# A change to a kernel

A Trainium2 kernel in raw Bass. Each change is traced through the code before it is run; then its result is given, and at the end why.

## The inputs

From the reference program:

~~~python
D_MODEL = 1024
BATCH = 1
SEQ = 512
DEPTH = 1
CHUNK = 64
QBLK = 128
N_MIXERS = 4
N_MEM = 256
ATT_HEADS = 16
ATT_HD = D_MODEL // ATT_HEADS
ML_HEADS = 4
ML_DK = D_MODEL // 2 // ML_HEADS
ML_DV = D_MODEL // ML_HEADS
GLA_HEADS = 4
GLA_DK = D_MODEL // 2 // GLA_HEADS
GLA_DV = D_MODEL // GLA_HEADS
GLA_RANK = 16
GLA_TAU = 16.0
XA_HEADS = 4
XA_HD = D_MODEL // XA_HEADS
D_FF = 2816
CONV_W = 3
DN_ALPHA = (2.0 * DEPTH) ** 0.25
DN_BETA = (8.0 * DEPTH) ** -0.25
LN_EPS = 1e-5
RMS_EPS = 1e-6
FOX_F_BIAS = 2.0
ML_F_BIAS = 3.0
SB_IN = 3 * D_MODEL
FOX_IN = 3 * D_MODEL + ATT_HEADS
ML_WIDTHS = [ML_HEADS * ML_DK, ML_HEADS * ML_DK, ML_HEADS * ML_DV, ML_HEADS * ML_DV, ML_HEADS, ML_HEADS]
GLA_WIDTHS = [GLA_HEADS * GLA_DK, GLA_HEADS * GLA_DK, GLA_HEADS * GLA_DV, GLA_HEADS * GLA_DV, GLA_RANK]
F32 = jnp.float32
DEPTH_2 = 2
N_A = DEPTH_2 // 2
N_B = DEPTH_2 - N_A
EPS = 1e-6
D_FF_2 = ((8 * D_MODEL + 3 * 256 - 1) // (3 * 256)) * 256
SSM_EXPAND = 2
CONV_W_2 = 4
def setup_inputs(seed=0):
    out = dict(first_inputs(seed))
    for name, value in second_inputs(seed + 1).items():
        if name != "x":
            out[name + "_2"] = value
    return out
def setup_inputs(seed=0):
    import zlib
    import numpy as np
    out = dict(_drawn_inputs(seed))
    spreads = {}
    factors = {'ffn_conv_b': 3.667, 'cmp_pos_k_2': 7.18}
    for name, (base, spread) in spreads.items():
        noise = np.random.default_rng([zlib.crc32(name.encode()), seed]).standard_normal(out[name].shape)
        drawn = base * np.exp(spread * noise) if base else spread * noise
        out[name] = __import__('jax').numpy.asarray(drawn.astype(out[name].dtype))
    for name, factor in factors.items():
        out[name] = (out[name] * factor).astype(out[name].dtype)
    return out
~~~

## The kernel

This version passes the check below. Parts that the changes do not touch are left out, as marked.

~~~python
from contextlib import ExitStack, contextmanager
import numpy as np
import concourse.bass as bass
from concourse import mybir
F32 = mybir.dt.float32
F32R = mybir.dt.float32r
BF16 = mybir.dt.bfloat16
ALU = mybir.AluOpType
ACT = mybir.ActivationFunctionType
AX = mybir.AxisListType
P = 128
SEQ, D = 512, 1024
TB = SEQ // P
KC = D // P
# ... lines 15 to 21 left out
HD, ROT = 64, 16
KV, QG = 4, 4
N_CMP, CMP = 31, 32
ALPHA = 2.0 ** 0.25
NEG = -1.0e30
LN_EPS = 1e-5
SOFTPLUS_MAX = 40.0
class Turns:
    def __init__(self):
        self.seen, self.turn, self.step = {}, None, {}
    def __call__(self, sem, n=1):
        self.seen[sem.name] = self.seen.get(sem.name, 0) + n
# ... lines 34 to 40 left out
    def loop(self, eng, count, steps):
        before = dict(self.seen)
        self.step = {s.name: n for s, n in steps.items()}
        with eng.Fori(0, count) as turn:
            self.turn = turn
            yield turn
            self.turn = None
        grown = {k: v - before.get(k, 0) for k, v in self.seen.items() if v != before.get(k, 0)}
        assert grown == {k: v for k, v in self.step.items() if v}, f"a turn waits for {grown}, given {self.step}"
        for k, v in grown.items():
            self.seen[k] = before.get(k, 0) + v * count
        self.step = {}
# ... lines 53 to 69 left out
    for half in range(2):
# ... lines 71 to 78 left out
def rotary_tables():
    half = ROT // 2
# ... lines 81 to 90 left out
def compressed_masks():
    t = np.arange(SEQ).reshape(TB, P).T[:, :, None]
    c = np.arange(CMP)[None, None, :]
    mask = np.where((16 * c + 31 <= t) & (c < N_CMP), 0.0, NEG).astype(np.float32)
    same = (np.arange(P)[:, None] // CMP == np.arange(4)[None, :]).astype(np.float32)
    return np.concatenate([mask.reshape(P, TB * CMP), same], axis=1)
def param_rows(a):
# ... lines 98 to 109 left out
    for tile, entries in enumerate(plan):
        row = 0
        for name, src in entries:
            yield tile, row, name, src
            row += src.shape[0]
# ... lines 115 to 121 stand in the diff
DONE0 = 1
PAIRS0 = 2
TURNED0 = 4
# ... lines 125 to 127 left out
def build(nc, a, out):
    ctx = ExitStack()
    def sem(name):
        return ctx.enter_context(nc.semaphore(name))
    LINE = 512
    top = [33 * LINE]
    def place(name, shape, dt=F32, at=None):
        size = int(np.prod(shape[1:])) * (2 if dt == BF16 else 4)
        offset = top[0] if at is None else at
        if at is None:
            top[0] += -(-size // 32) * 32
        return nc.alloc_sbuf_tensor_at(name, shape, dt, offset=offset)
# ... lines 140 to 143 left out
    acth = place("acth", [P, KC, SEQ], F32R)
    actl = place("actl", [P, KC, SEQ], F32R)
    h = place("h", [P, TB, D])
    ident = place("ident", [P, P])
    ident_b = place("ident_b", [P, P], BF16)
# ... lines 149 to 157 stand in the diff
    causal6 = place("causal6", [P, 6 * P])
    COLS = top[0]
    cols = place("cols", [P, 4 * P])
# ... lines 161 to 166 left out
    c_silu = place("c_silu", [P, KC])
    modv = place("modv", [P, N_MOD])
    gains = place("gains", [P, 5, KC])
# ... lines 170 to 175 stand in the diff
    arena_end = 229368
    assert ARENA + 2 * FC * SEQ * 4 <= arena_end, (ARENA, arena_end)
    hid_h = place("hid_h", [P, FC, SEQ], F32R, at=ARENA)
    hid_l = place("hid_l", [P, FC, SEQ], F32R, at=ARENA + FC * SEQ * 4)
    o = ARENA
# ... lines 181 to 193 stand in the diff
    mraw = place("mraw", [P, 2, KC, 256], at=o); o += 16384
    macc = place("macc", [P, 6, 256], at=o); o += 6144
    macc2 = place("macc2", [P, 2, 256], at=o); o += 2048
# ... lines 197 to 201 left out
    gate_diag = place("gate_diag", [P, KC, P], at=WIDE)
# ... lines 203 to 287 left out
    T_STRIPS = {3: 0, 2: 512, 0: 896, 1: 1024}
# ... lines 289 to 292 left out
    ps = ctx.enter_context(nc.psum_tensor("ps", [P, 8, 512], F32))
# ... lines 294 to 297 left out
    bank_free = sem("bank_free")
    params = sem("params")
# ... lines 300 to 307 left out
    set_up = sem("set_up")
    dve_step = sem("dve_step")
    act_step = sem("act_step")
    h_sum = sem("h_sum")
    norm_moments = sem("norm_moments")
    norm_root = sem("norm_root")
    moments = sem("moments")
# ... lines 315 to 321 stand in the diff
    sp_ready = sem("sp_ready")
    logw_ready = sem("logw_ready")
    w_ready = sem("w_ready")
    o_ready = sem("o_ready")
    o_free = sem("o_free")
# ... lines 327 to 424 left out
    C_SCB, C_SNORM = 216, 240
# ... lines 426 to 428 left out
    def feature_units(w, c0):
        v = w.rearrange("(k p) c -> p k c", p=P)
        return lambda i: v[:, :, bass.ds(c0 + 256 * i, 256)]
# ... lines 432 to 440 stand in the diff
    def _(sp_q):
        turns = Turns()
        parity = [0]
# ... lines 444 to 450 left out
        def feature_loads(pairs, w, c0):
            with turns.loop(sp_q, pairs, {unit_ready: 2}) as i:
                for u in range(2):
                    load(feature_units(w, c0)(2 * i + u))
        def token_loads(halves, w, c0, kc=KC):
            units = -(-kc // 4)
            with turns.loop(sp_q, halves, {unit_ready: units}) as i:
# ... lines 458 to 513 left out
    def _(pe):
        turns = Turns()
# ... lines 516 to 576 left out
        def mod_columns(units):
            for u in range(units):
                pe.wait_ge(mod_acc, MODS + turns(mod_acc))
                for j in range(2):
                    last = nc.tensor.matmul(ps[:, 6, 2 * u + j:2 * u + j + 1], macc[:, u, P * j:P * j + P], ones_c[:],
                                            start=True, stop=True, skip_group_check=True)
            last.then_inc(mod_cols, 1)
        def to_features(src, blocks=TB, chunks=KC, ready=None):
            for t in range(blocks):
                if ready is not None:
# ... lines 587 to 590 left out
                for j in range(chunks // 4):
                    pe.wait_ge(turned_free, turns(turned_free))
                    bank = 4 + (t * (chunks // 4) + j) % 4
                    for c in range(4):
                        last = nc.tensor.transpose(ps[:, bank, P * c:P * c + P],
# ... lines 596 to 640 stand in the diff
            def head_scores(hd):
                for t in range(TB):
                    bank = 2 * (hd % 2) + t // 2
                    if t % 2 == 0 and hd >= 2:
                        pe.wait_ge(probs, 4 * (hd - 1))
                    for c in range(2):
                        last = nc.tensor.matmul(ps[:, bank, MEM * (t % 2):MEM * (t % 2) + MEM],
                                                qx[:, 2 * hd + c, P * t:P * t + P], kx[:, 2 * hd + c, :],
                                                start=t % 2 == 0 and c == 0, stop=c == 1, skip_group_check=True)
# ... lines 650 to 772 left out
        def compressed_weights():
            for side in range(2):
                half = slice(HD * side, HD * side + HD)
                for tb in range(TB):
                    for c in range(KC):
                        c0 = CMP * (KC * (tb % 2) + c)
# ... lines 779 to 790 left out
        def nsa_attention():
            def job_scores(n, g):
                hd, w = query_head(n), n % 2
                for tb in T_STRIPS:
                    if n:
                        pe.wait_ge(n_exps, turns(n_exps))
                    for part, k in enumerate((kdup_l, kdup_h)):
                        nc.tensor.matmul(ps[:, tb, 0:P * tb + P], q_st[:, hd, P * tb:P * tb + P],
                                         k[:, KV * w + g, 0:P * tb + P], start=part == 0, stop=False,
                                         skip_group_check=True)
                    nc.tensor.matmul(ps[:, tb, P * tb:P * tb + P], ident_b[:], causal_b[:], start=False, stop=True,
                                     skip_group_check=True).then_inc(n_scores, 1)
            def job_outputs(n):
                hd, w, pair = query_head(n), n % 2, n // 4
# ... lines 805 to 815 left out
            with turns.loop(pe, KV, {q_in[0]: 64, q_in[1]: 64, v_in: 2, n_exps: 32, n_diag: 8, n_lo: 24,
# ... lines 817 to 819 left out
                for n in range(2 * QG):
# ... lines 821 to 836 left out
                    for r, blocks in enumerate(ROUNDS):
                        if r == 2:
                            pe.wait_ge(n_lo, turns.turn * 24 + turns.seen.get("n_lo", 0) + 1)
                        for b, (sb, tb) in enumerate(blocks):
                            off = T_STRIPS[tb] + P * sb
# ... lines 842 to 855 left out
        def dt_and_sums():
# ... lines 857 to 874 left out
            for t in range(2):
                last = nc.tensor.matmul(ps[:, 5, P:P + SSM_H], ones, dta[:, t, :], start=t == 0, stop=t == 1,
                                        skip_group_check=True)
            last.then_inc(acs_ready, 1)
        def scan():
            segs = [(0, 0, 256), (1, 256, 128), (2, 384, 256), (3, 640, 128)]
            def sum_rows(hd):
                bank = 6 + hd % 2
                for ch in range(2):
                    for b in range(2):
                        last = nc.tensor.matmul(ps[:, bank, 256 * ch + P * b:256 * ch + 256],
                                                dtag[:, 2 * ch + b, hd:hd + 1].to_broadcast([P, P]),
                                                causal6[:, 0:256 - P * b], start=ch == 0 and b == 0, stop=b == 1,
                                                skip_group_check=True)
                last.then_inc(acs_rows, 1)
            pe.wait_ge(acs_out, 1)
            with turns.loop(pe, SSM_G, {group_in: 3, heads_staged: 2, xdt_ready: 1, cb_out: 1, decay_arg: 8, mixed: 8,
# ... lines 892 to 894 left out
                for ch in range(2):
                    for b in range(2):
                        nc.tensor.matmul(ps[:, 6 + ch, 256 * b:256 * b + 256 - P * b],
                                         bst[:, 256 * ch + P * b:256 * ch + P * b + P],
                                         cst[:, 256 * ch + P * b:256 * ch + 256], start=b == 0, stop=True,
                                         skip_group_check=True)
# ... lines 901 to 910 left out
                for hd in range(HPG):
                    pe.wait_ge(mixed, turns(mixed))
                    w = decay[:, hd % 2, :]
                    for t in range(TB):
                        for b in range(t % 2 + 1):
                            key, off, _ = segs[t - t % 2 + b]
                            q0 = off + (P * (t % 2) if b == 0 else 0)
                            last = nc.tensor.matmul(ps[:, t, 64 * hd:64 * hd + 64], w[:, q0:q0 + P],
                                                    xdt[:, key, 64 * hd:64 * hd + 64],
                                                    start=hd == 0 and b == 0, stop=b == t % 2,
                                                    skip_group_check=True)
# ... lines 922 to 935 left out
        feature_pairs(4, acth, actl, mods=QK_MODS)
        token_pairs(2, acth, actl, mods=4)
# ... lines 938 to 944 left out
        token_pairs(2, acth, actl, mods=4, free=h_sum)
# ... lines 946 to 948 left out
        feature_pairs(2, acth, actl, mods=4)
        cross_attention()
        token_pairs(2, acth, actl, mods=4, free=h_sum)
# ... lines 952 to 959 left out
        feature_pairs(4, acth, actl, free=conv_done, after=turn_chunks, extra=tok_steps)
        feature_pairs(1, acth, actl, free=conv_done, after=turn_chunks, extra=tok_steps)
        feature_pairs(1, acth, actl, free=conv_done)
# ... lines 963 to 989 left out
        token_pairs(2, acth, actl, free=branch_out)
# ... lines 991 to 993 left out
    def _(act):
        turns = Turns()
        def split(slot):
            act.wait_ge(raw_full[slot], turns(raw_full[slot], 16))
            nc.scalar.activation(whi[:, slot, :], raw[:, slot, :], ACT.Copy).then_inc(hi_ready, 1)
        PAIR = {marks: 4, raw_full[0]: 16, raw_full[1]: 16}
        def feature_copies(pairs, dst, scale=1.0, n=SEQ):
            with turns.loop(act, pairs, PAIR) as i:
                for u in range(2):
                    for j in range(2):
                        act.wait_ge(marks, turns(marks))
                        nc.scalar.activation(dst[:, 4 * i + 2 * u + j, 0:n], ps[:, 2 * u + j, 0:n], ACT.Copy,
                                             scale=scale).then_inc(bank_free, 1)
# ... lines 1007 to 1021 left out
        def modulated_block(hi, t, gain, shift, chunks=KC):
            for j in range(chunks // 4):
# ... lines 1024 to 1029 left out
                else:
                    act.wait_ge(turned_free, TURNED0 + turns(turned_free) - 2)
                    for c in range(4):
                        cc = 4 * j + c
                        last = nc.scalar.activation(temporary[:, P * c:P * c + P],
                                                    ps[:, 4 + r % 4, P * c:P * c + P], ACT.Identity,
                                                    scale=gain(cc), bias=shift(cc) if shift else 0.0)
                    last.then_inc(act_step, 1)
                    act.wait_ge(act_step, turns(act_step))
                nc.scalar.activation(hi[:, 4 * j:4 * j + 4, P * t:P * t + P],
                                     temporary.rearrange("p (c q) -> p c q", c=4), ACT.Copy).then_inc(turned_hi, 1)
# ... lines 1041 to 1043 left out
        def norm_rows(t):
            act.wait_ge(norm_root, turns(norm_root))
            nc.scalar.activation(normed[:, t, :], h[:, t, :], ACT.Copy, scale=norm_rstd[:, t:t + 1]) \
# ... lines 1047 to 1050 left out
                if t:
                    modulated_block(hi, t - 1, gain, shift)
            modulated_block(hi, TB - 1, gain, shift)
        def load_gb(n):
# ... lines 1055 to 1079 stand in the diff
                for t in range(TB):
                    nc.scalar.activation(px[:, hd % 2, t, :],
                                         ps[:, 2 * (hd % 2) + t // 2, MEM * (t % 2):MEM * (t % 2) + MEM], ACT.Exp,
                                         bias=small[:, 4 * (hd % 2) + t:4 * (hd % 2) + t + 1],
# ... lines 1084 to 1086 left out
            for hd in range(XA_HEADS):
                if hd + 1 < XA_HEADS:
                    exps(hd + 1)
                for m in range(MB):
                    act.wait_ge(probs_turned, 2 * hd + m + 1)
                    nc.scalar.activation(pxt[:, m, :], ps[:, 4 + m, :], ACT.Copy).then_inc(probs_copied, 1)
                for c in range(2):
                    act.wait_ge(heads_out, 2 * hd + c + 1)
                    nc.scalar.activation(acth[:, 2 * hd + c, :], ps[:, 6 + c, :], ACT.Copy).then_inc(evac_hi, 1)
        def conv_ffn():
            with turns.loop(act, FC // 2, PAIR | {hid_ready: 2, conv_done: 4, hid_value: 2}) as i:
# ... lines 1098 to 1111 left out
                for j in range(2):
                    act.wait_ge(hid_value, HID0 + turns(hid_value))
                    nc.scalar.activation(hid_h[:, 2 * i + j, :], conv_t[:, j, :], ACT.Copy).then_inc(evac_hi, 1)
                act.wait_ge(hid_ready, turns(hid_ready, 2))
        def branch_copies(kc, last=False, branch=branch, following=None):
# ... lines 1117 to 1135 left out
        def gated_ffn(layer, last=False, following=None):
# ... lines 1137 to 1149 left out
        def conv_pairs(pairs, first, to_tokens):
            with turns.loop(act, pairs, PAIR | {conv_done: 4, tok_turned: 4 * to_tokens}) as i:
                for u in range(2):
                    for j in range(2):
# ... lines 1154 to 1156 left out
                        nc.scalar.activation(conv4[:, b, :], ps[:, b, :], ACT.Identity,
                                             scale=cols[:, bass.ds(C_SCW + 72 + c, 1)],
                                             bias=cols[:, bass.ds(C_SCB + c, 1)]).then_inc(taps, 1)
# ... lines 1160 to 1172 left out
        def mamba():
# ... lines 1174 to 1200 left out
            act.wait_ge(act_step, turns(act_step))
            nc.scalar.activation(dt_e[:], dt_e[:], ACT.Ln, bias=1.0).then_inc(dt_log, 1)
            act.wait_ge(acs_out, 1)
            nc.scalar.activation(eacs[:], acs[:], ACT.Exp)
            nc.scalar.activation(tail[:], tail[:], ACT.Exp).then_inc(tail_ready, 1)
        def scan():
            act.wait_ge(tok_free, 4 + 20)
            with turns.loop(act, SSM_G, {decay_arg: 8, group_y: 1}) as g:
                act.wait_ge(group_y, turns(group_y) - 1 + DONE0)
                for dst, src in ((bst[:], bct[:, g, :]), (cst[:], bct[:, 4 + g, :]),
                                 (btk[:], tok[:, 0:2, bass.ds(P * g + DI, P)])):
                    nc.scalar.activation(dst, src, ACT.Copy).then_inc(group_in, 1)
                for hd in range(HPG):
                    act.wait_ge(decay_arg, turns(decay_arg))
                    nc.scalar.activation(decay[:, hd % 2, :], decay[:, hd % 2, :], ACT.Exp).then_inc(decay_exp, 1)
        def rotated_out(dst, banks):
            for b in range(banks):
                act.wait_ge(rot_ready, turns(rot_ready))
                n = turns.seen["rot_ready"] - 1
                nc.scalar.activation(dst[:, b, :], ps[:, 4 + n % 4, :], ACT.Copy).then_inc(rot_hi, 1)
        def compression():
            for w in range(2):
                act.wait_ge(dup_free, KV * w + KV)
                nc.scalar.activation(kcph[:, w, :, :], kcp[:, w, :, :], ACT.Copy).then_inc(blocks_hi, 1)
            rotated_out(kdup_h, 2 * KV)
            act.wait_ge(hid_padded, 2)
            for w in range(2):
                act.wait_ge(marks, turns(marks))
                split(0)
                for j in range(2):
# ... lines 1231 to 1234 left out
                    nc.scalar.activation(hid_v[:, j, :, :, 0:N_CMP] if w else hid_k[:, j, :, 0:N_CMP], x, ACT.Silu) \
                        .then_inc(bank_free, 1)
                split(1)
        def nsa_attention():
            def job_exps(n):
                for tb, off in T_STRIPS.items():
                    act.wait_ge(n_max, turns(n_max))
                    w = P * tb + P
                    nc.scalar.activation(pn[:, n % 2, off:off + w], ps[:, tb, 0:w], ACT.Exp,
                                         bias=nst[:, n % 2, 0, tb:tb + 1],
                                         accum_out=nst[:, n % 2, 1, tb:tb + 1]).then_inc(n_exps, 1)
            with turns.loop(act, KV, {n_max: 32, n_turned: 24, n_outs: 2}) as g:
                job_exps(0)
                for n in range(2 * QG):
                    if n + 1 < 2 * QG:
                        job_exps(n + 1)
                    for r, blocks in enumerate(ROUNDS):
                        act.wait_ge(n_turned, turns(n_turned))
                        w = P * len(blocks)
                        nc.scalar.activation(pnt_h[:, 512 * r:512 * r + w], ps[:, 4 + (3 * n + r) % 2, 0:w],
                                             ACT.Copy).then_inc(n_hi, 1)
                    if n in (QG, 2 * QG - 1):
                        act.wait_ge(n_outs, turns(n_outs))
                        pair = int(n > QG)
# ... lines 1259 to 1265 stand in the diff
            n = src.shape[0]
            act.dma_start(x_in[row:row + n, tile, :], src).then_inc(params, 16)
        turned_his(acth)
# ... lines 1269 to 1271 left out
        nc.scalar.activation(cols[:], ps[:, 4, :], ACT.Copy).then_inc(turned_hi, 1)
# ... lines 1273 to 1275 left out
        feature_copies(2, q_t, 0.125)
        feature_copies(2, k_t)
        token_splits(2)
        stick_breaking()
        act.wait_ge(o_free, 2 + KC)
# ... lines 1281 to 1313 left out
        for t in range(TB):
            act.wait_ge(marks, turns(marks))
            nc.scalar.activation(v_h[:, t, :], ps[:, t, :], ACT.Copy).then_inc(v_hi, 1)
# ... lines 1317 to 1321 left out
        nc.scalar.activation(w_gate_h[:], w_gate[:], ACT.Copy).then_inc(gate_hi, 1)
# ... lines 1323 to 1339 left out
        branch_copies(KC, branch=branch_low, following=(acth, *modulation(3, 72)))
        gated_ffn(1, last=True)
    @block.vector
    def _(dve):
        turns = Turns()
# ... lines 1345 to 1348 left out
        def lo_part(dst, src, hi):
            return nc.vector.tensor_tensor(dst, src, hi.bitcast(F32), ALU.subtract)
# ... lines 1351 to 1410 left out
        def norm_block(t):
            dve.wait_ge(h_ready, turns.seen["h_ready"])
# ... lines 1413 to 1415 left out
        def residual_norm(kc=KC, mods=0, col=0, then_norm=False):
            units = -(-kc // 4)
            def finish(t):
# ... lines 1419 to 1422 left out
                nc.vector.tensor_tensor(x, x, gb[:, 1, :], ALU.add).then_inc(h_ready, 1)
# ... lines 1424 to 1426 left out
            for i in range(2):
# ... lines 1428 to 1435 left out
                for t in range(TB):
                    dve.wait_ge(marks, turns(marks))
                    x = h[:, t, 512 * i:512 * i + 512]
                    nc.vector.scalar_tensor_tensor(out=x, in0=x, scalar=ALPHA, in1=ps[:, t, :], op0=ALU.mult,
                                                   op1=ALU.add).then_inc(h_sum, 1)
# ... lines 1441 to 1449 left out
                if i == 0:
                    split(1)
                    if mods:
# ... lines 1453 to 1480 stand in the diff
                for k in range(2):
                    dve.wait_ge(scores, 2 * hd + k + 1)
                    last = nc.vector.tensor_reduce(small[:, 16 + b + 2 * k:18 + b + 2 * k],
                                                   ps[:, 2 * (hd % 2) + k, :].rearrange("p (t m) -> p t m", t=2),
                                                   AX.X, ALU.max)
                last.then_inc(dve_step, 1)
                dve.wait_ge(dve_step, turns(dve_step))
                nc.vector.tensor_scalar(small[:, b:b + 4], small[:, 16 + b:20 + b], -1.0, None, ALU.mult) \
                    .then_inc(score_max, 1)
            def normalise(hd):
# ... lines 1491 to 1494 left out
                nc.vector.tensor_tensor(px[:, hd % 2, :, :], px[:, hd % 2, :, :],
                                        small[:, 24 + b:28 + b].unsqueeze(2).to_broadcast([P, TB, MEM]),
                                        ALU.mult).then_inc(probs_normed, 1)
            maxima(0)
            for hd in range(XA_HEADS):
# ... lines 1500 to 1502 left out
                for c in range(2):
                    dve.wait_ge(evac_hi, turns(evac_hi))
                    lo_part(actl[:, 2 * hd + c, :], ps[:, 6 + c, :], acth[:, 2 * hd + c, :]).then_inc(heads_free, 1)
        def conv_ffn():
            with turns.loop(dve, FC // 2, {hi_ready: 2, taps: 4, dve_step: 4, gated: 2, evac_hi: 2,
# ... lines 1508 to 1529 left out
                for j in range(2):
                    dve.wait_ge(evac_hi, turns(evac_hi))
                    lo_part(hid_l[:, 2 * i + j, :], conv_t[:, j, :], hid_h[:, 2 * i + j, :]).then_inc(hid_ready, 1)
# ... lines 1533 to 1590 left out
        def gated_ffn(gate, last=False):
# ... lines 1592 to 1644 left out
        def scan():
            dve.wait_ge(tail_ready, 1)
            with turns.loop(dve, SSM_G, {heads_staged: 2, dve_step: 4, cb_ready: 1, acs_rows: 8, head_y: 8,
# ... lines 1648 to 1663 left out
                for hd in range(HPG):
# ... lines 1665 to 1667 left out
                    for t in range(TB):
                        ch, b = t // 2, t % 2
                        off, n = 384 * ch + 256 * b, 256 - P * b
# ... lines 1671 to 1704 left out
        def rotate(src, chunks, outputs, hi, lo, table):
            def split_out(c):
                for n in range(outputs * c, outputs * c + outputs):
                    dve.wait_ge(rot_hi, turns(rot_hi))
                    bank = 4 + (turns.seen["rot_hi"] - 1) % 4
# ... lines 1710 to 1748 left out
        def compressed_weights():
# ... lines 1750 to 1754 left out
            mask = cmp_mask[:, 0:TB * CMP].rearrange("p (t c) -> p t c", t=TB).unsqueeze(2)
# ... lines 1756 to 1772 left out
            nc.vector.tensor_tensor(pc[:], pc[:], wide(3), ALU.mult).then_inc(c_probs, 1)
        def nsa_attention():
# ... lines 1775 to 1778 left out
            with turns.loop(dve, KV, {dve_step: 8, n_scores: 32, n_hi: 24, n_exps: 32, n_out_hi: 2}) as g:
                for tb in T_STRIPS:
                    maximum(0, tb)
                for n in range(2 * QG):
# ... lines 1783 to 1799 left out
                    if n in (QG, 2 * QG - 1):
                        pair = int(n > QG)
                        dve.wait_ge(n_out_hi, turns(n_out_hi))
                        lo_part(actl[:, 2 * g + pair, :], ps[:, 6 + pair, :], acth[:, 2 * g + pair, :]) \
                            .then_inc(n_taken, 1)
        def make_diag(gate):
            last = nc.vector.tensor_tensor(gate_diag[:], ident[:].unsqueeze(1).to_broadcast([P, KC, P]),
                                           modv[:, gate:gate + KC].unsqueeze(2).to_broadcast([P, KC, P]), ALU.mult)
            return last.then_inc(diag_ready, 1)
        dve.sem_inc(bank_free, FREE0)
# ... lines 1810 to 1814 left out
        dve.sem_inc(group_y, DONE0)
        dve.sem_inc(n_taken, PAIRS0)
        dve.sem_inc(mod_acc, MODS)
# ... lines 1818 to 1827 stand in the diff
        dve.wait_ge(turned_hi, turns(turned_hi))
        nc.vector.tensor_copy(small[:, 0:1], cols[:, 0:1]).then_inc(turned_free, 1)
        dve.wait_ge(c_ready, 1)
        splits(4, mods=QK_MODS, col=0)
        token_banks(2, lambda i, t: nc.vector.tensor_copy(v_s[:, t, bass.ds(512 * i, 512)], ps[:, t, :]),
# ... lines 1833 to 1836 left out
        token_banks(2, lambda i, t: nc.vector.tensor_copy(vx[:, t, bass.ds(512 * i, 512)], ps[:, t, :]), nt=MB,
                    mods=2, col=56)
        residual_norm(mods=4, col=64)
        turned_los(actl, acth)
# ... lines 1841 to 1844 left out
        turned_los(actl, acth)
# ... lines 1846 to 1853 left out
        modulated_los(actl, acth, shape=(0, 0))
# ... lines 1855 to 1859 left out
        lo_part(wdt_l[:], wdt[:], wdt_h[:]).then_inc(wdt_lo, 1)
# ... lines 1861 to 1870 left out
        modulated_los(actl, acth, shape=(2, 24))
# ... lines 1872 to 1875 left out
        modulated_los(actl, acth, shape=(4, 96))
# ... lines 1877 to 1879 left out
        for t in range(TB):
            dve.wait_ge(v_hi, t + 1)
            lo_part(v_l[:, t, :], ps[:, t, :], v_h[:, t, :]).then_inc(bank_free, 1)
# ... lines 1883 to 1887 left out
        modulated_los(actl, acth, shape=(1, 48))
# ... lines 1889 to 1896 left out
        modulated_los(actl, acth, shape=(3, 72))
        split(1)
        turns(marks, 10)
        gated_ffn(88, last=True)
    @block.gpsimd
    def _(pool):
        turns = Turns()
        def inverse_roots(eps, src=mean_var[:, :, 1], dst=rstd[:], n=TB):
            pool.wait_ge(moments, turns(moments))
            nc.gpsimd.tensor_scalar(dst, src, eps, None, ALU.add).then_inc(pool_step, 1)
# ... lines 1907 to 1909 left out
        def block_root(t, eps, ready, mv, dst, done):
            pool.wait_ge(ready, turns(ready))
            nc.gpsimd.tensor_scalar(dst[:, t:t + 1], mv[:, t, 1:2], eps, None, ALU.add).then_inc(pool_step, 1)
# ... lines 1913 to 1929 left out
        def scan():
            pool.wait_ge(acs_out, 1)
            pool.wait_ge(tok_free, 4 + 20)
            with turns.loop(pool, SSM_G, {group_y: 1, heads_staged: 2, decay_exp: 8, cb_out: 1, mixed: 8,
# ... lines 1934 to 1940 left out
                for hd in range(HPG):
# ... lines 1942 to 1945 left out
                    if hd < TB:
                        nc.gpsimd.tensor_tensor(
                            dx[:, hd, :].rearrange("p (h d) -> p h d", h=HPG),
                            tok[:, hd, bass.ds(512 * g, 512)].rearrange("p (h d) -> p h d", h=HPG),
                            heads[:, 2, bass.ds(HPG * g, HPG)].unsqueeze(2).to_broadcast([P, HPG, 64]), ALU.mult) \
# ... lines 1951 to 1956 left out
        nc.gpsimd.memset(strict_b[:], 0.0).then_inc(pool_step, 1)
        pool.wait_ge(pool_step, turns(pool_step))
        nc.gpsimd.affine_select(out=strict_b[:], in_=strict_b[:], pattern=[[1, P]], compare_op=ALU.is_gt, fill=NEG,
                                base=0, channel_multiplier=-1).then_inc(set_up, 1)
        nc.gpsimd.memset(causal_b[:], 0.0).then_inc(pool_step, 1)
        pool.wait_ge(pool_step, turns(pool_step))
        nc.gpsimd.affine_select(out=causal_b[:], in_=causal_b[:], pattern=[[-1, P]], compare_op=ALU.is_ge, fill=NEG,
# ... lines 1964 to 1980 stand in the diff
        mod_loads(2, 4, a["mod_w_2"][1], 8)
        block_roots(LN_EPS, False)
        mod_loads(2, 4, a["mod_w_2"][1], 16)
# ... lines 1984 to 2002 left out
        with turns.loop(pool, KV, {n_taken: 2, v_in: 2, n_diag: 8, n_fac: 8}) as g:
            for n in range(2 * QG):
                if n == 0:
# ... lines 2006 to 2008 left out
                    nc.gpsimd.tensor_copy(v_st[:, :, :, :, 1, :].rearrange("p s t w c -> p (s t) w c"),
                                          v_hl[:].rearrange("p s t (w c) -> p (s t) w c", w=2)
                                          [:, :, :, bass.ds(HD * g, HD)]).then_inc(v_in, 1)
# ... lines 2012 to 2034 left out
    for name, array in given.items():
# ... lines 2036 to 2042 left out
~~~

## The check

Each version is built for the chip and then run in the instruction-level simulator with its race detector on. The run must end, and the outputs must be finite and agree with the reference within bounds. A version can fail by a data race, a semaphore race, a deadlock, NaN or inf, wrong values, a read of memory that it has not written, or a refusal by the build. The simulator fills memory that was never written with NaN and refuses most reads of bytes that still belong to an earlier tile.

## Change 1, to the kernel above

~~~diff
--- before.py
+++ after.py
@@ -115,7 +115,7 @@
 N_PARAMS = 2 + 15
 N_MOD = 2 * 48 + 16
 NSA_PARAMS = 6
-SET_UP = 5
+SET_UP = 6
 FREE0 = 4
 SLOTS = 2
 HID0 = 2
@@ -149,9 +149,9 @@
     strict_b = place("strict_b", [P, P], BF16)
     causal_b = place("causal_b", [P, P], BF16)
     SUFFIX = top[0]
-    neg_suffix = place("neg_suffix", [P, P])
+    neg_suffix = place("neg_suffix", [P, P], F32R)
     ONES = top[0]
-    neg_ones = place("neg_ones", [P, P])
+    neg_ones = place("neg_ones", [P, P], F32R)
     norm_stats = place("norm_stats", [P, TB, 2, 6], at=ONES)
     norm_mv = place("norm_mv", [P, TB, 2], at=ONES + 192)
     norm_rstd = place("norm_rstd", [P, TB], at=ONES + 224)
@@ -170,6 +170,7 @@
     top[0] = -(-top[0] // LINE) * LINE
     WIDE = top[0]
     gb = place("gb", [P, 2, D])
+    suffix_in = place("suffix_in", [P, P], at=WIDE)
     conv_t = place("conv_t", [P, 4, SEQ], at=WIDE)
     top[0] = -(-top[0] // LINE) * LINE
     ARENA = top[0]
@@ -181,13 +182,13 @@
     q_t = place("q_t", [P, KC, SEQ], at=o); o += 16384
     k_t = place("k_t", [P, KC, SEQ], at=o); o += 16384
     v_s = place("v_s", [P, TB, D], at=o); o += 16384
-    qst = place("qst", [P, 2, SEQ], at=o); o += 4096
-    kst = place("kst", [P, 2, SEQ], at=o); o += 4096
-    vst = place("vst", [P, 2, TB, P], at=o); o += 4096
+    PAIR_COLS = 2560
+    sp = place("sp", [P, 2, PAIR_COLS], at=o); o += 2 * PAIR_COLS * 4
+    sp_h = place("sp_h", [P, PAIR_COLS], F32R, at=o); o += PAIR_COLS * 4
+    sp_l = place("sp_l", [P, PAIR_COLS], F32R, at=o); o += PAIR_COLS * 4
     CAUSAL = 1280
-    sp_e = place("sp_e", [P, 2, CAUSAL], at=o); o += 2 * CAUSAL * 4
-    sp = place("sp", [P, 2, CAUSAL], at=o); o += 2 * CAUSAL * 4
-    wts = place("wts", [P, 2, CAUSAL], at=o); o += 2 * CAUSAL * 4
+    wts = [place("wts0", [P, CAUSAL], at=WIDE), place("wts1", [P, CAUSAL], at=o)]
+    o += CAUSAL * 4
     assert o <= arena_end, (o, arena_end)
     x_in = place("x_in", [P, 4, P], at=ARENA)
     o = ARENA + 69632
@@ -315,7 +316,8 @@
     rstd_ready = sem("rstd_ready")
     h_ready = sem("h_ready")
     evac_hi = sem("evac_hi")
-    staged = sem("staged")
+    sp_hi = sem("sp_hi")
+    sp_lo = sem("sp_lo")
     z_ready = sem("z_ready")
     capped = sem("capped")
     log_ready = sem("log_ready")
@@ -432,9 +434,16 @@
     def token_units(w, c0, k0, nk):
         v = w.rearrange("(k p) c -> p k c", p=P)
         return lambda i: v[:, k0:k0 + nk, bass.ds(c0 + 512 * i, 512)]
-    def strip(sb):
-        bank, c0 = [(0, 0), (1, 0), (2, 0), (1, 384)][sb]
-        return bank, c0, [0, 512, 896, 1152][sb], SEQ - P * sb
+    UNITS = (((0, 0),), ((1, 0),), ((0, 1), (0, 3)), ((1, 1), (1, 3)), ((0, 2), (1, 2)))
+    def unit_of(hd, sb):
+        return {0: hd, 1: 2 + hd, 3: 2 + hd, 2: 4}[sb]
+    def unit_cols(hd, sb):
+        return {0: 0, 1: 0, 3: 384, 2: 256 * hd}[sb]
+    def pair_cols(hd, sb):
+        return 512 * unit_of(hd, sb) + unit_cols(hd, sb)
+    W_OFF = {0: 0, 1: 512, 3: 896, 2: 1024}
+    def keys_of(sb):
+        return SEQ - P * sb
     engines = ExitStack()
     block = engines.enter_context(nc.Block())
     @block.sync
@@ -596,45 +605,96 @@
                                                    src[:, t, P * (4 * j + c):P * (4 * j + c) + P], ident[:])
                     last.then_inc(turned, 1)
         def stick_breaking():
+            def score(bank, pair, hd, sb, start):
+                half, c0 = slice(HD * hd, HD * hd + HD), unit_cols(hd, sb)
+                nc.tensor.matmul(ps[:, bank, c0:c0 + keys_of(sb)], k_t[half, pair, P * sb:P * sb + P],
+                                 q_t[half, pair, P * sb:SEQ], start=start, stop=False, skip_group_check=True)
+            def mask(bank, hd, sb):
+                c0 = unit_cols(hd, sb)
+                return nc.tensor.matmul(ps[:, bank, c0:c0 + P], ident_b[:], strict_b[:], start=False, stop=False,
+                                        skip_group_check=True)
+            def first_scores(pair):
+                if pair:
+                    pe.wait_ge(sp_ready, 2 * pair)
+                score(0, pair, 0, 0, True)
+                score(1, pair, 1, 0, True)
+                mask(0, 0, 0)
+                mask(1, 1, 0).then_inc(z_ready, 1)
+                score(2, pair, 0, 1, True)
+                score(3, pair, 1, 1, True)
+                score(2, pair, 0, 3, False)
+                score(3, pair, 1, 3, False)
+                score(4, pair, 0, 2, True)
+                for sb in (1, 3):
+                    for hd in range(2):
+                        mask(2 + hd, hd, sb)
+                mask(4, 0, 2)
+                score(4, pair, 1, 2, False)
+                last = mask(4, 1, 2)
+                last.then_inc(z_ready, 1)
+            def bank_of(pair, u):
+                return 5 + (5 * pair + u) % 2
+            def sums(pair, u):
+                bank = bank_of(pair, u)
+                for part in (sp_h, sp_l):
+                    for hd, sb in UNITS[u]:
+                        c0, n = unit_cols(hd, sb), keys_of(sb)
+                        for j in range(sb, TB):
+                            nj, off = keys_of(j), pair_cols(hd, j)
+                            last = nc.tensor.matmul(ps[:, bank, c0 + n - nj:c0 + n],
+                                                    (neg_suffix if j == sb else neg_ones)[:], part[:, off:off + nj],
+                                                    start=False, stop=part is sp_l and j == TB - 1,
+                                                    skip_group_check=True)
+                last.then_inc(logw_ready, 1)
+            def head_units(pair):
+                if pair:
+                    pe.wait_ge(w_ready, 5 * pair)
+                for u in range(2):
+                    score(bank_of(pair, u), pair, u, 0, True)
+                for u in range(2):
+                    mask(bank_of(pair, u), u, 0)
+                pe.wait_ge(sp_hi, pair + 1)
+                pe.wait_ge(sp_lo, pair + 1)
+                sums(pair, 0)
+                sums(pair, 1)
+            def tail_units(pair):
+                pe.wait_ge(w_ready, 5 * pair + 2)
+                for sb in (1, 3):
+                    for hd in range(2):
+                        score(bank_of(pair, 2 + hd), pair, hd, sb, sb == 1)
+                for sb in (1, 3):
+                    for hd in range(2):
+                        mask(bank_of(pair, 2 + hd), hd, sb)
+                sums(pair, 2)
+                sums(pair, 3)
+                pe.wait_ge(w_ready, 5 * pair + 3)
+                for hd in range(2):
+                    score(bank_of(pair, 4), pair, hd, 2, hd == 0)
+                    mask(bank_of(pair, 4), hd, 2)
+                sums(pair, 4)
+            def values(pair):
+                pe.wait_ge(o_free, 2 + pair)
+                pe.wait_ge(w_ready, 5 * pair + 5)
+                for sb in range(TB):
+                    for hd in range(2):
+                        half, c0 = slice(HD * hd, HD * hd + HD), P * pair + HD * hd
+                        last = nc.tensor.matmul(ps[half, 7, P * sb:SEQ], v_s[:, sb, c0:c0 + HD],
+                                                wts[hd][:, W_OFF[sb]:W_OFF[sb] + keys_of(sb)], start=sb == 0,
+                                                stop=sb == TB - 1, skip_group_check=True)
+                last.then_inc(o_ready, 1)
             banks_out()
             turns_out()
-            with turns.loop(pe, 4, {staged: 6, w_ready: 12, sp_ready: 4, o_free: 2}):
-                for pair in range(2):
-                    pe.wait_ge(staged, turns(staged, 3))
-                    for hd in range(2):
-                        half = slice(64 * hd, 64 * hd + 64)
-                        for sb in (0, 1, 3, 2):
-                            bank, c0, _, n = strip(sb)
-                            nc.tensor.matmul(ps[:, 3 * hd + bank, c0:c0 + n], kst[half, pair, P * sb:P * sb + P],
-                                             qst[half, pair, P * sb:SEQ], start=sb != 3, stop=False,
-                                             skip_group_check=True)
-                            last = nc.tensor.matmul(ps[:, 3 * hd + bank, c0:c0 + P], ident_b[:], strict_b[:],
-                                                    start=False, stop=False, skip_group_check=True)
-                            if sb != 1:
-                                last.then_inc(z_ready, 1)
-                    for hd in range(2):
-                        pe.wait_ge(sp_ready, turns(sp_ready))
-                        for sb in (2, 3, 1, 0):
-                            bank, c0, _, n = strip(sb)
-                            for j in range(sb, TB):
-                                _, _, offj, nj = strip(j)
-                                last = nc.tensor.matmul(ps[:, 3 * hd + bank, c0 + n - nj:c0 + n],
-                                                        (neg_suffix if j == sb else neg_ones)[:],
-                                                        sp[:, hd, offj:offj + nj],
-                                                        start=False, stop=j == TB - 1, skip_group_check=True)
-                            if sb != 3:
-                                last.then_inc(logw_ready, 1)
-                    pe.wait_ge(o_free, turns(o_free))
-                    for hd in range(2):
-                        half = slice(64 * hd, 64 * hd + 64)
-                        pe.wait_ge(w_ready, turns(w_ready, 3))
-                        for sb in range(TB):
-                            _, _, off, n = strip(sb)
-                            last = nc.tensor.matmul(ps[half, 6 + pair, P * sb:SEQ], vst[:, pair, sb, half],
-                                                    wts[:, hd, off:off + n], start=sb == 0, stop=sb == TB - 1,
-                                                    skip_group_check=True)
-                    last.then_inc(o_ready, 1)
-            pe.wait_ge(o_free, turns.seen["o_free"] + 2)
+            first_scores(0)
+            for pair in range(KC + 1):
+                if pair + 1 < KC:
+                    first_scores(pair + 1)
+                if pair:
+                    tail_units(pair - 1)
+                    values(pair - 1)
+                if pair < KC:
+                    head_units(pair)
+            pe.wait_ge(o_free, 2 + KC)
+            turns(o_free, KC)
         def cross_attention():
             banks_out()
             turns_out()
@@ -1055,25 +1115,44 @@
             act.dma_start(gb[:, 0, :], a["ln_g"][0:1, n, :].to_broadcast([P, D])).then_inc(gb_in, 16)
             act.dma_start(gb[:, 1, :], a["ln_b"][0:1, n, :].to_broadcast([P, D])).then_inc(gb_in, 16)
         def stick_breaking():
-            with turns.loop(act, 4, {capped: 4, act_step: 4, logw_ready: 12, o_ready: 2}) as i:
-                for pair in range(2):
+            PARTS = (slice(0, 1024), slice(1024, PAIR_COLS))
+            def exponentials(pair):
+                for n, c in enumerate(PARTS):
+                    act.wait_ge(capped, 2 * pair + n + 1)
+                    nc.scalar.activation(sp[:, pair % 2, c], sp[:, pair % 2, c], ACT.Exp).then_inc(act_step, 1)
+            def logarithms(pair):
+                act.wait_ge(act_step, turns(act_step, 2))
+                for c in PARTS:
+                    nc.scalar.activation(sp[:, pair % 2, c], sp[:, pair % 2, c], ACT.Ln, bias=1.0) \
+                        .then_inc(log_ready, 1)
+            def weights(pair, u):
+                act.wait_ge(o_ready, pair)
+                act.wait_ge(logw_ready, 5 * pair + u + 1)
+                bank = 5 + (5 * pair + u) % 2
+                if u < 4:
+                    off = W_OFF[UNITS[u][0][1]]
+                    last = nc.scalar.activation(wts[u % 2][:, off:off + 512], ps[:, bank, :], ACT.Exp)
+                else:
                     for hd in range(2):
-                        act.wait_ge(capped, turns(capped))
-                        nc.scalar.activation(sp_e[:, hd, :], sp_e[:, hd, :], ACT.Exp) \
-                            .then_inc(act_step, 1)
-                        act.wait_ge(act_step, turns(act_step))
-                        nc.scalar.activation(sp_e[:, hd, :], sp_e[:, hd, :], ACT.Ln, bias=1.0) \
-                            .then_inc(log_ready, 1)
-                    for hd in range(2):
-                        for strips in ((2,), (3, 1), (0,)):
-                            act.wait_ge(logw_ready, turns(logw_ready))
-                            for sb in strips:
-                                bank, c0, off, n = strip(sb)
-                                last = nc.scalar.activation(wts[:, hd, off:off + n],
-                                                            ps[:, 3 * hd + bank, c0:c0 + n], ACT.Exp)
-                            last.then_inc(w_ready, 1)
-                    act.wait_ge(o_ready, turns(o_ready))
-                    nc.scalar.activation(acth[:, 2 * i + pair, :], ps[:, 6 + pair, :], ACT.Copy).then_inc(evac_hi, 1)
+                        last = nc.scalar.activation(wts[hd][:, W_OFF[2]:W_OFF[2] + 256],
+                                                    ps[:, bank, 256 * hd:256 * hd + 256], ACT.Exp)
+                last.then_inc(w_ready, 1)
+            exponentials(0)
+            logarithms(0)
+            for pair in range(KC + 1):
+                if pair + 1 < KC:
+                    exponentials(pair + 1)
+                if pair:
+                    for u in (2, 3, 4):
+                        weights(pair - 1, u)
+                if pair + 1 < KC:
+                    logarithms(pair + 1)
+                if pair:
+                    act.wait_ge(o_ready, pair)
+                    nc.scalar.activation(acth[:, pair - 1, :], ps[:, 7, :], ACT.Copy).then_inc(evac_hi, 1)
+                if pair < KC:
+                    for u in range(2):
+                        weights(pair, u)
         def cross_attention():
             def exps(hd):
                 act.wait_ge(score_max, hd + 1)
@@ -1259,7 +1338,7 @@
                         nc.scalar.activation(acth[:, 2 * g + pair, :], ps[:, 6 + pair, :], ACT.Copy) \
                             .then_inc(n_out_hi, 1)
         act.dma_start(ident[:], a["c_ident"]).then_inc(ident_in, 16)
-        act.dma_start(neg_suffix[:], a["c_neg_suffix"]).then_inc(params, 16)
+        act.dma_start(suffix_in[:], a["c_neg_suffix"]).then_inc(params, 16)
         act.dma_start(causal6[:], a["c_causal6"]).then_inc(params, 16)
         act.wait_ge(pool_step, 1)
         for tile, row, name, src in param_rows(a):
@@ -1453,28 +1532,33 @@
                         mod_store(mods, col)
             finish(TB - 1)
         def stick_breaking():
-            with turns.loop(dve, 4, {z_ready: 12, log_ready: 4, evac_hi: 2}) as i:
-                for pair in range(2):
-                    for hd in range(2):
-                        for strips in ((0,), (1, 3), (2,)):
-                            dve.wait_ge(z_ready, turns(z_ready))
-                            for sb in strips:
-                                bank, c0, off, n = strip(sb)
-                                last = nc.vector.tensor_scalar(sp_e[:, hd, off:off + n],
-                                                               ps[:, 3 * hd + bank, c0:c0 + n], SOFTPLUS_MAX, None,
-                                                               ALU.min)
-                        last.then_inc(capped, 1)
-                    for hd in range(2):
-                        dve.wait_ge(log_ready, turns(log_ready))
-                        for sb in range(TB):
-                            bank, c0, off, n = strip(sb)
-                            last = nc.vector.scalar_tensor_tensor(
-                                out=sp[:, hd, off:off + n], in0=ps[:, 3 * hd + bank, c0:c0 + n], scalar=1.0,
-                                in1=sp_e[:, hd, off:off + n], op0=ALU.mult, op1=ALU.max)
-                        last.then_inc(sp_ready, 1)
+            PARTS = (slice(0, 2), slice(2, 5))
+            def banked(x, c):
+                return x[:, 512 * c.start:512 * c.stop].rearrange("p (b n) -> p b n", n=512)
+            def caps(pair):
+                for n, c in enumerate(PARTS):
+                    dve.wait_ge(z_ready, 2 * pair + n + 1)
+                    nc.vector.tensor_scalar(banked(sp[:, pair % 2], c), ps[:, c, :], SOFTPLUS_MAX, None, ALU.min) \
+                        .then_inc(capped, 1)
+            def maxima(pair):
+                for n, c in enumerate(PARTS):
+                    dve.wait_ge(log_ready, 2 * pair + n + 1)
+                    x = banked(sp[:, pair % 2], c)
+                    nc.vector.scalar_tensor_tensor(out=x, in0=ps[:, c, :], scalar=1.0, in1=x, op0=ALU.mult,
+                                                   op1=ALU.max).then_inc(sp_ready, 1)
+            caps(0)
+            maxima(0)
+            for pair in range(KC + 1):
+                if pair + 1 < KC:
+                    caps(pair + 1)
+                if pair < KC:
+                    dve.wait_ge(sp_hi, pair + 1)
+                    lo_part(sp_l[:], sp[:, pair % 2, :], sp_h[:]).then_inc(sp_lo, 1)
+                if pair + 1 < KC:
+                    maxima(pair + 1)
+                if pair:
                     dve.wait_ge(evac_hi, turns(evac_hi))
-                    lo_part(actl[:, 2 * i + pair, :], ps[:, 6 + pair, :], acth[:, 2 * i + pair, :]) \
-                        .then_inc(o_free, 1)
+                    lo_part(actl[:, pair - 1, :], ps[:, 7, :], acth[:, pair - 1, :]).then_inc(o_free, 1)
         def cross_attention():
             def maxima(hd):
                 b = 4 * (hd % 2)
@@ -1818,10 +1902,12 @@
         dve.sem_inc(turned_free, 4)
         dve.sem_inc(o_free, 2)
         dve.sem_inc(unit_ready, SLOTS)
-        nc.vector.memset(neg_ones[:], -1.0).then_inc(set_up, 1)
         nc.vector.memset(ones_c[:], 1.0).then_inc(set_up, 1)
         dve.wait_ge(ident_in, 16)
         nc.vector.tensor_copy(ident_b[:], ident[:]).then_inc(set_up, 1)
+        nc.vector.tensor_scalar(neg_ones[:], ident[:], 0.0, -1.0, ALU.mult, ALU.add).then_inc(set_up, 1)
+        dve.wait_ge(params, 16 * N_PARAMS)
+        nc.vector.tensor_copy(neg_suffix[:], suffix_in[:]).then_inc(set_up, 1)
         turned_los(actl, acth)
         split(0)
         split(1)
@@ -1964,17 +2050,11 @@
                                 base=0, channel_multiplier=1).then_inc(set_up, 1)
         mod_loads(4, QK_MODS, a["mod_w_2"][0], 0)
         mod_loads(2, 4, a["mod_w_2"][0], 16)
-        pool.wait_ge(bank_free, 4 + 24)
-        with turns.loop(pool, 4, {o_free: 2, staged: 6}) as i:
-            for pair in range(2):
-                pool.wait_ge(o_free, turns(o_free))
-                c = 2 * i + pair
-                nc.gpsimd.tensor_copy(qst[:, pair, :], q_t[:, c, :]).then_inc(staged, 1)
-                pool.wait_ge(staged, turns(staged))
-                nc.gpsimd.tensor_copy(kst[:, pair, :], k_t[:, c, :]).then_inc(staged, 1)
-                pool.wait_ge(staged, turns(staged))
-                nc.gpsimd.tensor_copy(vst[:, pair, :, :], v_s[:, :, bass.ds(P * c, P)]).then_inc(staged, 1)
-                pool.wait_ge(staged, turns(staged))
+        for pair in range(KC):
+            pool.wait_ge(sp_ready, 2 * pair + 2)
+            if pair:
+                pool.wait_ge(logw_ready, 5 * pair)
+            nc.gpsimd.tensor_copy(sp_h[:], sp[:, pair % 2, :]).then_inc(sp_hi, 1)
         pool.wait_ge(o_free, 2 + KC)
         mod_loads(2, 2, a["mod_w_2"][1], 0)
         mod_loads(2, 2, a["mod_w_2"][1], 4)
~~~

### Trace

1. The hunks in order.
- `SET_UP` goes from 5 to 6.
- `neg_suffix` and `neg_ones` become F32R.
- `suffix_in` is placed at `WIDE`, over `gb` and `conv_t`.
- `qst`, `kst`, `vst` and `sp_e` go. `sp` grows to [P,2,2560], `sp_h` and `sp_l` arrive, and `wts` becomes two tiles, one of them at `WIDE`.
- Semaphore `staged` goes; `sp_hi` and `sp_lo` arrive.
- `strip` gives way to `UNITS`, `unit_cols`, `pair_cols` and `W_OFF`.
- PE, ACT and DVE `stick_breaking` become unrolled pipelines over 8 pairs: scores in banks 0-4, log weights in banks 5 and 6, output in bank 7.
- ACT loads `suffix_in`; DVE makes both constants; Pool writes `sp_h` instead of staging.

2. Set-up count. DVE increments `set_up` for `ones_c`, `ident_b`, `neg_ones` and `neg_suffix`; Pool does so for `strict_b` and `causal_b`. That is 6, equal to `SET_UP`. `neg_ones` is ident*0-1, read after `dve.wait_ge(ident_in, 16)`. `suffix_in` is read after `dve.wait_ge(params, 16 * N_PARAMS)`. Those DMAs are issued by ACT, the last 15 of them after `act.wait_ge(pool_step, 1)`, and need nothing from DVE in the printed lines, so no cycle shows. The new F32R operands are written by compute engines, not by a DMA.

3. Space. After 49152 bytes of q, k and v, the old layout added 12288+30720, ending at ARENA+92160. The new one adds 20480+10240+10240+5120, ending at ARENA+95232. Growth is 3072 bytes. ARENA depends on lines 140-143 and 161-166, which are left out, so the total cannot be formed; the assert stays a small risk.

4. Do new tiles collide with `mraw`, `macc` and `macc2`? These sit at ARENA+69632 to 94208. `sp` ends at exactly 69632. `sp_h` covers 69632-79872 and Pool writes it after its earlier `mod_loads`, whose internals are left out. `sp_l` and `wts1` lie over `macc`. PE reads `macc` in `mod_columns` before it enters `first_scores(0)`, and `sp_l` is written only after `sp_hi`, which follows `sp_ready`, which follows `z_ready`. The next `mod_loads` sits behind `pool.wait_ge(o_free, 2 + KC)`, after the last readers.

5. Score layout. Units 0 and 1 are 512 columns each; units 2 and 3 hold sb 1 (0-383) and sb 3 (384-511); unit 4 holds two 256-wide halves. All five banks are filled, so DVE's whole-bank reads of `ps[:, c, :]` meet no unwritten column. In bank 2, sb 1 has start=True and sb 3 start=False. The Trainium skill's PSUM page says a `first_mm` clears the whole bank's bits and a later write overwrites where a bit is clear, so sb 3 overwrites and the masks add. Bank 4: head 0 starts, then its mask adds to columns 0-127, then head 1 overwrites 256-511.

6. Could two row tiles write one bank together? The heads use partitions 0-63 and 64-127 of `k_t`. In banks 0-3, each bank has one head only. In bank 4, `score(4, pair, 0, 2, True)` is followed by full-height masks, the last being `mask(4, 0, 2)`, before `score(4, pair, 1, 2, False)`. In `tail_units`, unit 4 has a mask between the heads. Every pair sharing a bank is thus separated by a matmul that occupies all rows.

7. Bank reuse, banks 0-4. `first_scores(1)` waits `sp_ready` 2, both maxima of pair 0; `first_scores(4)` waits 8. `caps(pair)` waits 2*pair+1, then +2, matching two `z_ready` increments per pair. PE completes matmuls in order, so the second increment covers banks 2-4.

8. Banks 5 and 6. Pair 0 uses 5,6,5,6,5; pair 1 uses 6,5,6,5,6. `head_units(1)` waits `w_ready` 5. `tail_units(0)` waits 2, and 3 before unit 4 reuses the bank of unit 2. `weights` for unit u waits `logw_ready` 5*pair+u+1, so ACT reads one bank while PE works in the other. Before pair 0, bank 6 may carry modulation columns that DVE reads; `first_scores(1)` waits `sp_ready` 2 ahead of `head_units(0)`, and DVE reaches that only after its earlier work.

9. Bank 7. `values(pair)` waits `o_free` 2+pair, so the DVE subtraction of pair-1 is complete. ACT reads after `o_ready`, DVE after `evac_hi`. The two heads write different partition halves with their own start, clearing different quadrants.

10. SBUF reuse. Is `sp_h` overwritten while read? Pool for pair 1 waits `sp_ready` 4, and DVE issues `lo_part` of pair 0 before `maxima(1)`; it waits `logw_ready` 5, the last PE sum of pair 0. `sp_l` of pair 1 follows `sp_hi` 2, which inherits that wait. `caps(2)` writes `sp[:, 0]`: Pool's copy of pair 0 was covered by `sp_hi` 1, and DVE's own read by `z_ready` 5, which PE raises only after `sp_ready` 4. `lo_part` reads DVE's own maxima through `sp_hi`, not queue order. ACT's Ln waits `act_step` for both Exps of its pair. `wts` is rewritten only after `o_ready` reaches the pair.

11. Deadlock walk, iteration 1. PE: `first_scores(2)` needs `maxima(1)`, from DVE iteration 0, which needs `logarithms(1)`, ACT iteration 0. DVE then does `caps(2)` and waits `sp_hi` 2, hence `logw_ready` 5, hence `tail_units(0)`, which needs `w_ready` 2 from ACT iteration 0 and 3 from ACT iteration 1. ACT first needs `caps(2)`, already passed. `logarithms(2)` follows, then `values(0)`, evacuation, and `weights(1, 0..1)`, fed by `head_units(1)`, which needs `sp_lo` 2. No cycle. In iteration 8, `tail_units(7)` and `values(7)` bring `o_ready` to 8 and `o_free` to 10, meeting the final waits.

12. Index check of `sums`. `part[:, off:off + nj]` takes `pair_cols(hd, j)`, e.g. hd 1, j 3: 512*3+384=1920, nj=128, inside 2560 and equal to the bank-3 position. The output ends at c0+n. For j=sb the suffix matrix applies, later blocks get -1: the same sum as before, split into high and low. `W_OFF` gives 0, 512, 896, 1024 with widths 512, 384, 128, 256; unit 2 writes 512-1023, covering sb 1 and sb 3. Mask values of -1e30 give softplus 0 and weight 0.

13. Does `wts0` at `WIDE` meet `gb`? `load_gb` calls lie in left-out lines; `act.wait_ge(o_free, 2 + KC)` after `stick_breaking` comes before lines 1281 on, where a first load would fit. Lines 1269-1271 and 1273-1275 are not shown. `suffix_in` itself is consumed long before the first `wts0` write.

14. Does PE read finished `q_t`, `k_t` and `v_s` without Pool's old `bank_free` wait of 28? The copies feed `bank_free`, and `banks_out()`, whose body is left out, precedes the reads. The second half of the work is also ordered by `sp_ready`. Counts of `evac_hi` (8) and `act_step` (16) equal the old totals, and `turns(o_free, KC)` keeps the PE count at 8.

15. Weighing: no printed line leads to a fault. The remaining risks are ARENA's total, an early `gb` load and the body of `banks_out`. The riskiest new access is Pool's single-buffered `sp_h`, closed by `pool.wait_ge(logw_ready, 5 * pair)` together with `sp_ready`. The forecast is that the version will pass.

Verdict before the run: it passes the check (chance of passing: 80 in 100).

### Result

The version failed with a data race.

~~~text
PsumBankConflict: PSUM bank conflict (core 0): PE WRITE(ps) and the earlier PE WRITE(ps) both use PSUM bank 4, partitions 0-31, and nothing orders them: the earlier instruction is PE instruction #669 and engine PE is only synchronized with PE instructions through #660. PSUM collision: two Tensor Engine matmuls from different row tiles (stationary operands at SBUF partitions 0 and 64, tiling mode 64x128) write the same PSUM bank quadrant (partitions 0-127 and 0-127) without ordering. The PE array runs different row tiles of one tiling mode concurrently; on trn2 this is NRT error 1004 (PSUM_COLLISION) at 4 or more fp32 columns per matmul and silently wrong sums at 1-2 columns.
Prior Instruction I-1237 :  PE Matmult out=[dt.float32@ps_set+2048:[[4096, 128], [1, 256]]] in=[dt.float32@q_t_80_set+256:[[4096, 64], [1, 256]], dt.float32@k_t_81_set+256:[[4096, 64], [1, 128]]] start_tensor_calc=True stop_tensor_calc=False tile_size=(64, 128) tile_position=(0, 0) 
Current Instruction I-1243 :  PE Matmult out=[dt.float32@ps_set+2304:[[4096, 128], [1, 256]]] in=[dt.float32@q_t_80_set+262400:[[4096, 64], [1, 256]], dt.float32@k_t_81_set+262400:[[4096, 64], [1, 128]]] start_tensor_calc=False stop_tensor_calc=False tile_size=(64, 128) tile_position=(64, 0) 
~~~

## Trying a fix

Step 6 already looked at this pair and cleared it wrongly: I-1237 is `score(4, pair, 0, 2, True)` at partition 0, I-1243 `score(4, pair, 1, 2, False)` at partition 64, both in bank 4. The full-height masks between them are no wait: PE #669 lies beyond #660. Unit 4 in `tail_units` repeats it.

~~~diff
--- before.py
+++ after.py
@@ -319,4 +319,5 @@
     sp_hi = sem("sp_hi")
     sp_lo = sem("sp_lo")
+    head_in = sem("head_in")
     z_ready = sem("z_ready")
     capped = sem("capped")
@@ -629,5 +630,6 @@
                     for hd in range(2):
                         mask(2 + hd, hd, sb)
-                mask(4, 0, 2)
+                mask(4, 0, 2).then_inc(head_in, 1)
+                pe.wait_ge(head_in, turns(head_in))
                 score(4, pair, 1, 2, False)
                 last = mask(4, 1, 2)
@@ -670,6 +672,10 @@
                 pe.wait_ge(w_ready, 5 * pair + 3)
                 for hd in range(2):
+                    if hd:
+                        pe.wait_ge(head_in, turns(head_in))
                     score(bank_of(pair, 4), pair, hd, 2, hd == 0)
-                    mask(bank_of(pair, 4), hd, 2)
+                    last = mask(bank_of(pair, 4), hd, 2)
+                    if hd == 0:
+                        last.then_inc(head_in, 1)
                 sums(pair, 4)
             def values(pair):
~~~

PE now waits for the completion of head 0's mask, and with it of head 0's score, before head 1 writes the shared bank, in both places. `head_in` rises once per wait and only on PE, 16 times in all, so no cycle or count mismatch arises. One semaphore is added. The main risk is a second fault that the first one hid, most likely an access to `WIDE` or the arena in left-out lines. Chance of passing: 83 in 100.

The patched version passed the check.

The pass confirms that a PE wait between the two heads of unit 4 settles the report; the patched version was not run on a chip. The patch cures the fault at both places, though `tail_units` was not tested alone. The increment could instead ride on head 0's score, so that the masks need not complete before the wait is met.

## Why change 1 failed

The Trainium skill's PSUM page gives the rule: different row tiles may not access one bank at the same time, and software must synchronize them. Before the change, `3 * hd + bank` kept the heads in separate banks.

The page says that such a collision raises error 1004. Whether these two would overlap on a chip, with full-height masks and in-order completion between them, was not run.

The trace in hindsight. Step 6 went wrong. It asked the right question and closed it with "Every pair sharing a bank is thus separated by a matmul that occupies all rows." That such a matmul orders two row tiles was assumed; the trace cites nothing for it. The code printed between the two scores of unit 4 held no wait, neither in `first_scores` nor in the loop over `hd` in `tail_units`. Step 6 did limit the question correctly to unit 4.

Step 15's "no printed line leads to a fault" carries the error of step 6 into the verdict, and its list of remaining risks leaves out bank 4 and unit 4.

Step 9 saw the heads in bank 7 as separate quadrants, and that point stands, since they write different partition halves; its matmuls also contract over all 128 partitions. The patched version passed with the rest of the pipeline unchanged.

To carry over. When a change packs results of matmuls of one tiling mode with stationary operands at different start partitions into one PSUM bank and the same quadrants, look for a completion wait or an explicit drain between them. A full-height matmul issued in between did not count as one for the checker.
